# A change to a kernel

A Trainium2 kernel in Tile. Each change is traced through the code before it is run; then its result is given, and at the end why.

## The inputs

From the reference program:

~~~python
D_MODEL = 1024
BATCH = 1
SEQ = 512
DEPTH = 1
POOL_WINDOWS = (2, 4, 8, 16)
POOL_WIDTH = D_MODEL // 2
POOL_GROUP = POOL_WIDTH // len(POOL_WINDOWS)
HEAD_DIM = 64
N_HEADS = (D_MODEL // 2) // HEAD_DIM
N_KV_HEADS = 2
ATTN_WIDTH = N_HEADS * HEAD_DIM
KV_WIDTH = N_KV_HEADS * HEAD_DIM
WINDOW = 128
BLOCK = 128
ROPE_THETA = 500000.0
ROT_DIM = HEAD_DIM // 4
MIX_WIDTH = POOL_WIDTH + ATTN_WIDTH
IN_WIDTH = POOL_WIDTH + ATTN_WIDTH + 2 * KV_WIDTH
D_FF = 2816
EPS = 1e-6
NEG_INF = -1e30
kernel_name = "hybrid_pool_swa_macaron_block"
_drawn_inputs = setup_inputs
def setup_inputs(seed: int = 0) -> dict:
    key = jax.random.key(seed)
    ks = jax.random.split(key, 24)
    f32 = jnp.float32
    def w(k, shape, fan_in):
        return jax.random.normal(k, shape, f32) * fan_in ** -0.5
    def gain(k, n):
        return 1.0 + 0.05 * jax.random.normal(k, (DEPTH, n), f32)
    x = jax.random.normal(ks[0], (BATCH, SEQ, D_MODEL), f32)
    offset = jax.random.randint(ks[1], (BATCH, 1), 0, 4096, jnp.int32)
    positions = offset + jnp.arange(SEQ, dtype=jnp.int32)[None, :]
    return {
        "x": x,
        "positions": positions,
        "ffn1_pre": gain(ks[2], D_MODEL),
        "ffn1_w_gu": w(ks[3], (DEPTH, D_MODEL, 2 * D_FF), D_MODEL),
        "ffn1_w_down": w(ks[4], (DEPTH, D_FF, D_MODEL), D_FF),
        "ffn1_post": gain(ks[5], D_MODEL),
        "mix_pre": gain(ks[6], D_MODEL),
        "w_in": w(ks[7], (DEPTH, D_MODEL, IN_WIDTH), D_MODEL),
        "w_pool": w(ks[8], (DEPTH, len(POOL_WINDOWS), POOL_GROUP, POOL_GROUP), POOL_GROUP),
        "pool_scale": 0.5 + 0.05 * jax.random.normal(ks[9], (DEPTH, POOL_WIDTH), f32),
        "sinks": 0.5 * jax.random.normal(ks[10], (DEPTH, N_HEADS), f32),
        "g_pool": gain(ks[11], POOL_WIDTH),
        "g_attn": gain(ks[12], ATTN_WIDTH),
        "w_out": w(ks[13], (DEPTH, MIX_WIDTH, D_MODEL), MIX_WIDTH),
        "mix_post": gain(ks[14], D_MODEL),
        "ffn2_pre": gain(ks[15], D_MODEL),
        "ffn2_w_gu": w(ks[16], (DEPTH, D_MODEL, 2 * D_FF), D_MODEL),
        "ffn2_w_down": w(ks[17], (DEPTH, D_FF, D_MODEL), D_FF),
        "ffn2_post": gain(ks[18], D_MODEL),
    }
def setup_inputs(seed=0):
    import zlib
    import numpy as np
    out = dict(_drawn_inputs(seed))
    spreads = {}
    factors = {'sinks': 8.0, 'ffn2_post': 3.684}
    for name, (base, spread) in spreads.items():
        noise = np.random.default_rng([zlib.crc32(name.encode()), seed]).standard_normal(out[name].shape)
        drawn = base * np.exp(spread * noise) if base else spread * noise
        out[name] = __import__('jax').numpy.asarray(drawn.astype(out[name].dtype))
    for name, factor in factors.items():
        out[name] = (out[name] * factor).astype(out[name].dtype)
    return out
~~~

## The kernel

This version passes the check below. Parts that the changes do not touch are left out, as marked.

~~~python
from contextlib import ExitStack, contextmanager
import numpy as np
import concourse.bass as bass
import concourse.tile as tile
from concourse import mybir
from concourse._compat import with_exitstack
from concourse.masks import make_identity
F32 = mybir.dt.float32
BF16 = mybir.dt.bfloat16
F32R = mybir.dt.float32r
I32 = mybir.dt.int32
AF = mybir.ActivationFunctionType
ALU = mybir.AluOpType
AX = mybir.AxisListType
PSUM = bass.MemoryType.PSUM
P = 128
S = 512
D = 1024
NT = S // P
KD = D // P
FF = 2816
KF = FF // P
HD = 64
NH = 8
NKV = 2
PW = 512
NG = 4
WINDOWS = (2, 4, 8, 16)
ROT = 16
EPS = 1e-6
NEG = -1e30
CH = 256
NCH = FF // CH
TAIL = 4
PRODUCTS = (1, 5, 6, 3, 7, 2, 4)
BLOCKS = {1: (0, 0), 2: (1, 0), 3: (1, 1)}
CW = 256 + 16 * NG + 8
WB = 6
AB = 8
HB = 24
BIG = 8
AHEAD = 3
LAG = 1
SUMS = 10
WARM = 14
def shape_consts():
    c = np.zeros((P, CW), np.float32)
    i, j = np.arange(P)[:, None], np.arange(2 * P)[None, :]
    diff = i + P - j
    c[:, :256] = np.where((diff >= 0) & (diff < P), 0.0, NEG)
    for g, w in enumerate(WINDOWS):
        n = np.minimum(np.arange(16) + 1, w)
        c[:, 256 + 16 * g : 272 + 16 * g] = (np.float32(w) / n.astype(np.float32))[None, :]
    e = -np.arange(0, ROT, 2, dtype=np.float32) / np.float32(ROT)
    c[:, -8:] = np.power(np.float32(500000.0), e)[None, :]
    return c
# ... lines 57 to 61 left out
):
    nc = tc.nc
    cp = ctx.enter_context(tc.tile_pool(name="cp", bufs=1))
    ap = ctx.enter_context(tc.tile_pool(name="ap", bufs=AB))
    wp = ctx.enter_context(tc.tile_pool(name="wp", bufs=WB))
    wk = ctx.enter_context(tc.tile_pool(name="wk", bufs=3))
    sm = ctx.enter_context(tc.tile_pool(name="sm", bufs=4))
    banks_of, slots_of = {}, {}
    def use_banks(name, bufs):
        if banks_of:
            banks_of["stack"].close()
        banks_of["stack"] = ExitStack()
        banks_of["pool"] = banks_of["stack"].enter_context(
            tc.tile_pool(name=name, bufs=bufs, space=PSUM, reuse_waits="tile")
        )
    def use_slots(name, bufs):
        if slots_of:
            slots_of["stack"].close()
        slots_of["stack"] = ExitStack()
        slots_of["pool"] = slots_of["stack"].enter_context(
            tc.tile_pool(name=name, bufs=bufs, reuse_waits="tile")
        )
# ... lines 84 to 87 left out
    E = mybir.EngineType
    def in_order():
        return tc.manual_schedule(engines={E.PE, E.DVE, E.Activation, E.Pool})
    def bank(name):
        return banks_of["pool"].tile([P, 512], F32, tag="ps", name=name)
    def bank_pair(name):
        return banks_of["pool"].tile([P, 2, 512], F32, tag="pd", name=name)
    def slot(name, shape=(P, 512), dtype=F32):
        return slots_of["pool"].tile(list(shape), dtype, tag="h", name=name)
    def big(name, shape=(P, D)):
        return wk.tile(list(shape), F32, tag="big", bufs=BIG, name=name)
    class Weights:
        def __init__(self):
            self.loads, self.todo, self.raw, self.parts, self.index = [], [], {}, {}, {}
            self.loaded = self.made = 0
            self.run_ahead = 1
            self.hi, self.lo = nc.scalar, nc.vector
            self.open = {}
        def add_load(self, key, src, shape):
            self.loads.append((key, src if isinstance(src, list) else [(slice(0, P), src)], shape))
            return len(self.loads)
        def add(self, name, make, need=None, into=None):
            self.index[name] = len(self.todo)
            self.todo.append((name, need or len(self.loads), make, into))
        def load_to(self, n):
            while self.loaded < min(n, len(self.loads)):
                key, src, shape = self.loads[self.loaded]
                self.raw[key] = big(f"{key}_raw", shape)
                for at, part in src:
                    nc.sync.dma_start(self.raw[key][at], part)
                self.loaded += 1
        def split(self, name, shape):
            hi = wp.tile(list(shape), F32R, tag="hi", name=f"{name}_hi")
            lo = wp.tile(list(shape), F32R, tag="lo", name=f"{name}_lo")
            return hi, lo
        def make_to(self, n):
            while self.made < min(n, len(self.todo)):
# ... lines 125 to 140 left out
                self.made += 1
        def more(self, n):
            self.make_to(self.made + n)
        def put(self, hi, lo):
            self.hi, self.lo = hi, lo
            self.more(1)
        def get(self, name, ahead=AHEAD):
            self.make_to(self.index[name] + 1 + ahead)
            return self.parts[name]
    W = Weights()
    def add_plain(key, src, shape):
        W.add_load(key, src, shape)
        W.add(key, lambda: W.raw[key])
    def add_gate_up(name, w_gu, c):
        def block(m, kh):
            c0 = m * FF + c * CH
            src = w_gu[0, kh * 512 : (kh + 1) * 512, c0 : c0 + CH]
            return src.rearrange("(k p) c -> p k c", p=P)
# ... lines 159 to 177 left out
        def plus(to, x, y):
            nc.vector.tensor_tensor(raw[key[to]], raw[key[x]], raw[key[y]], ALU.add)
            return raw[key[to]]
        def s1():
            raw[key["s1"]] = big(f"{key['s1']}", shape)
            plus("s1", "c", "d")
            plus("c", "a", "c")
            return raw[key["s1"]]
# ... lines 186 to 204 left out
    dram = ctx.enter_context(tc.tile_pool(name="dram", bufs=1, space=bass.MemoryType.DRAM))
    wsums = {
        name: {i: dram.tile([FF // 2, 512], F32, name=f"{name}_t{i}") for i in (5, 6, 7, 4)}
# ... lines 208 to 222 left out
    def add_in(name, c0, w, kk):
        for q in range(KD // kk):
            src = w_in[0, q * kk * P : (q + 1) * kk * P, c0 : c0 + w]
            add_plain(f"{name}{q}", src.rearrange("(k p) c -> p k c", p=P), [P, kk, w])
    xs = [cp.tile([P, D], F32, name=f"x{t}") for t in range(NT)]
    def load_x(t):
        nc.sync.dma_start(xs[t], x[0, t * P : (t + 1) * P, :])
# ... lines 230 to 235 left out
    warm = cp.tile([1, 2], F32, name="warm")
    nc.vector.memset(warm, 0.0)
    nc.scalar.activation(warm, warm, AF.Silu)
    ident = cp.tile([P, P], F32, name="ident")
    make_identity(nc, ident)
    half = cp.tile([P, 1], F32, name="half")
    nc.gpsimd.memset(half, -0.5)
    ones = cp.tile([P, 1], F32, name="ones")
    nc.gpsimd.memset(ones, 1.0)
    rows = wk.tile([12, P], F32, tag="sqs", bufs=2, name="rows")
    cols = cp.tile([P, 12], F32, name="cols")
    COL = {"ps": 0, "gp": 4, "ga": 8}
    def col(nm, k):
        return cols[:, COL[nm] + k : COL[nm] + k + 1]
    add_ffn("f1", ffn1_w_gu, ffn1_w_down)
# ... lines 251 to 268 left out
    def gain(src, name):
        g = big(name)
        nc.sync.dma_start(g, src[0:1, :].to_broadcast([P, D]))
        return g
    def power(ms, name):
        r = sm.tile([P, 1], F32, tag="r", name=f"r_{name}")
        nc.gpsimd.tensor_tensor(r, ms, half, ALU.pow)
        return r
    def mean_square(ss2, eps, name):
        ms = sm.tile([P, 1], F32, tag="ms", name=f"ms_{name}")
        nc.vector.scalar_tensor_tensor(ms, ss2[:, 0:1], eps, ss2[:, 1:2], ALU.add, ALU.add)
        return ms
    def squares(parts, mult, name, split=False):
        ss2 = sm.tile([P, 2], F32, tag="ss2", name=f"ss2_{name}")
        for n in range(2):
            if n == 1 and split:
                junk = wk.tile([P, 512], F32, tag="sg2", bufs=2, name=f"j_{name}{n}")
                nc.vector.tensor_tensor_reduce(
                    junk, parts[n], parts[n], mult * mult, 0.0, ALU.mult, ALU.add, ss2[:, 1:2]
                )
                continue
            junk = wk.tile([P, 512], BF16, tag="junk", bufs=1, name=f"j_{name}{n}")
            nc.scalar.activation(junk, parts[n], AF.Square, scale=mult, accum_out=ss2[:, n : n + 1])
        return ss2
    def mm3(ps, wl, xr, first, last, open_=False):
        (wh, wlo), (xh, xlo) = wl, xr
        nc.tensor.matmul(ps, wh, xh, start=first, stop=False, skip_group_check=open_)
        nc.tensor.matmul(ps, wh, xlo, start=False, stop=False, skip_group_check=open_)
        nc.tensor.matmul(ps, wlo, xh, start=False, stop=last, skip_group_check=open_)
    def act_pair(name, shape=(P, 2, S)):
        hi = ap.tile(list(shape), F32R, tag="ahi", name=f"{name}_hi")
        lo = ap.tile(list(shape), F32R, tag="alo", name=f"{name}_lo")
        return hi, lo
    ROOT = 1.0 / 32.0
    def sizes(t, name, split=False):
        return squares([xs[t][:, :512], xs[t][:, 512:]], ROOT, f"{name}{t}", split)
    def scaled(t, r, g, name, between=lambda: None, xn=None):
        xn = xn or [slot(f"xn_{name}{t}{n}") for n in range(2)]
        for n in range(2):
            at = slice(n * 512, (n + 1) * 512)
            nc.vector.scalar_tensor_tensor(xn[n], xs[t][:, at], r, g[n], ALU.mult, ALU.mult)
            if n == 0:
                between()
        return xn
    def pre_norm(t, g, name, xn=None):
        r = power(mean_square(sizes(t, name), EPS, f"{name}{t}"), f"{name}{t}")
        return scaled(t, r, g, name, xn=xn)
    def transposes(t, xn, xT, name):
        for h in range(2):
            ps = bank(f"tr_{name}{t}{h}")
            for k in range(4):
                nc.tensor.transpose(
                    ps[:, k * P : (k + 1) * P], xn[h][:, k * P : (k + 1) * P], ident
                )
            at = slice(t * P, (t + 1) * P)
            src = ps.rearrange("p (j k t) -> p j k t", j=2, k=2)
            for j in range(2):
                nc.scalar.copy(xT[2 * h + j][0][:, :, at], src[:, j])
            for j in range(2):
                hi, lo = xT[2 * h + j]
                nc.vector.tensor_tensor(
                    lo[:, :, at], src[:, j], hi[:, :, at].bitcast(F32), ALU.subtract
                )
    def halves(g):
        return g[:, :512], g[:, 512:]
    def post_norm(t, parts, tmp, g, scale, name, dst=None):
        ss2 = squares(parts, ROOT / scale, f"{name}{t}")
        r = power(mean_square(ss2, EPS / (scale * scale), f"{name}{t}"), f"{name}{t}")
        for n in range(2):
            at = slice(n * 512, (n + 1) * 512)
            nc.vector.tensor_tensor(tmp[n], parts[n], g[:, at], ALU.mult)
        for n in range(2):
            at = slice(n * 512, (n + 1) * 512)
            nc.vector.scalar_tensor_tensor(xs[t][:, at], tmp[n], r, xs[t][:, at], ALU.mult, ALU.add)
            if dst is not None:
                nc.sync.dma_start(dst[:, at], xs[t][:, at])
    def quarters(name):
        parts = {(kh, th): act_pair(f"{name}b{kh}{th}", (P, 4, 256)) for kh in range(2) for th in range(2)}
        full = {
            (kh, th): [slot(f"{name}f{kh}{th}{q}", (P, 2, 256)) for q in range(2)]
            for kh in range(2) for th in range(2)
        }
        return parts, full
    def turned(t, kh, xn, name):
        ps = bank(f"tr_{name}{t}{kh}")
        for k in range(4):
            nc.tensor.transpose(
                ps[:, k * P : (k + 1) * P], xn[kh][:, k * P : (k + 1) * P], ident
            )
        return ps.rearrange("p (k t) -> p k t", k=4)
    def evacuate(src, t, kh, xq):
        at = slice((t % 2) * P, (t % 2 + 1) * P)
        hi, lo = xq[0][kh, t // 2]
        nc.scalar.mul(hi[:, :, at], src, -1.0)
        nc.vector.scalar_tensor_tensor(
            lo[:, :, at], src, -1.0, hi[:, :, at].bitcast(F32), ALU.mult, ALU.subtract
        )
    def keep(src, t, kh, xq):
        at = slice((t % 2) * P, (t % 2 + 1) * P)
        for q in range(2):
            nc.scalar.mul(xq[1][kh, t // 2][q][:, :, at], src[:, 2 * q : 2 * q + 2, :], -1.0)
    def transposes_ffn(t, xn, xq, name):
        for kh in range(2):
            src = turned(t, kh, xn, name)
            evacuate(src, t, kh, xq)
            keep(src, t, kh, xq)
    def token_sums(xq, name):
# ... lines 376 to 380 left out
        for q in range(2):
            b11, b12, b21, b22 = (full[i][q] for i in ((0, 0), (0, 1), (1, 0), (1, 1)))
            nc.vector.tensor_tensor(b11, b11, b12, ALU.subtract)
            nc.vector.tensor_tensor(b12, b22, b12, ALU.subtract)
            nc.vector.scalar_tensor_tensor(b22, b22, -1.0, b11, ALU.mult, ALU.subtract)
            nc.vector.scalar_tensor_tensor(b21, b21, -1.0, b22, ALU.mult, ALU.subtract)
            sums[q] = {5: b11, 7: b12, 6: b22, 4: b21}
        for p in (5, 6, 7, 4):
            hi, lo = out[p]
            for q in range(2):
                at = (slice(None), slice(2 * q, 2 * q + 2))
                nc.scalar.copy(hi[at], sums[q][p])
                nc.vector.tensor_tensor(lo[at], sums[q][p], hi[at].bitcast(F32), ALU.subtract)
        return out
    def product_late(ps, w, xt, first, last):
        for k in range(4):
            nc.tensor.matmul(ps, w[0][:, k], xt[0][:, k], start=first and k == 0, stop=False)
            nc.tensor.matmul(ps, w[1][:, k], xt[0][:, k], start=False, stop=False)
        for k in range(4):
            nc.tensor.matmul(ps, w[0][:, k], xt[1][:, k], start=False, stop=last and k == 3)
    def product(pair, half, w, xt, first=True, last=True):
        for j in range(2):
            at = slice(j * P, (j + 1) * P)
            for k in range(4):
                mm3(
                    pair[:, j, half], (w[0][:, k, at], w[1][:, k, at]), (xt[0][:, k], xt[1][:, k]),
                    first and k == 0, last and k == 3, True,
                )
    @contextmanager
    def behind(instructions):
        with ExitStack() as stack:
            for ins in instructions:
                stack.enter_context(tc.issue_after(ins))
            yield
    def gate_up(name, xq, hs, between):
        banks = {}
        def block(i):
            th, m, j = i // 4, (i // 2) % 2, i % 2
            if th == 0:
                banks[m, j] = bank(f"{name}_c{m}{j}")
            for kh in range(2):
                between(i, kh)
                product_late(
                    banks[m, j][:, th * 256 : (th + 1) * 256], W.get(f"{name}_c{m}{j}{kh}", 0),
                    xq[0][kh, th], kh == 0, kh == 1,
                )
# ... lines 427 to 431 left out
        xs_ = token_sums(xq, name)
        W.hi, W.lo = nc.scalar, nc.vector
        W.run_ahead = 3
        W.more(2)
        use_slots(f"{name}_blocks", 1)
        pool = slots_of["pool"]
        for g in range(0, NCH, 4):
            nq = min(4, NCH - g)
            hs.append(pool.tile([P, 4, nq, 256], F32, tag=f"h{nq}", bufs=NCH // nq if nq == 4 else 1, name=f"{name}_h{g}"))
        for j in range(2):
            sg = wk.tile([P, 2, 256], F32, tag="sg2", bufs=2, name=f"{name}_s0{j}")
            nc.scalar.activation(sg, banks[0, j].rearrange("p (h t) -> p h t", h=2), AF.Silu, scale=-1.0)
            nc.vector.scalar_tensor_tensor(
                hs[0][:, 2 * j : 2 * j + 2, 0], banks[1, j].rearrange("p (h t) -> p h t", h=2), -1.0,
# ... lines 446 to 448 left out
        def h_of(c):
            return [hs[c // 4][:, half::2, c % 4] for half in range(2)]
# ... lines 451 to 453 left out
        def operand(name):
            with behind(on_act[-LAG:][:1] + on_dve[-LAG:][:1]):
                return W.get(name)
        def multiply(px, h, sg):
            on_dve.append(nc.vector.tensor_tensor(h[0], px[:, :, a], sg[:, :, a], ALU.mult).ins)
            nc.vector.tensor_tensor(h[1], h[1], sg[:, :, b], ALU.mult)
        steps = sum_steps(name, {"f1": ffn1_w_down, "f2": ffn2_w_down}[name])
        def sum_some(c):
            tick = sm.tile([P, 1], F32, tag="r", name=f"{name}_k{c}")[:1]
            then = nc.gpsimd.tensor_copy(tick, hs[(c - 1) // 4][:1, 0, (c - 1) % 4, :1]).ins
            with behind([then]):
                for to, part, op in steps[:SUMS]:
                    nc.gpsimd.dma_start(to, part, accum_op=op, max_dma_last_dim=2048)
            del steps[:SUMS]
        def finish():
            px, w, h, sg = last
            product(px, a, w, xs_[4], False)
            multiply(px, h, sg)
        for c in range(1, NCH):
# ... lines 473 to 476 left out
            sg = wk.tile([P, 2, S], F32, tag="sg2", bufs=2, name=f"{name}_s{c}")
            h = h_of(c)
            product(px, a, operand(f"{nm}1"), xs_[1], last=False)
            on_act.append(nc.scalar.copy(sg[:, :, a], px[:, :, a]).ins)
            if last:
                finish()
# ... lines 483 to 486 left out
            product(py, a, operand(f"{nm}5"), xs_[5], last=False)
            on_act.append(nc.scalar.copy(h[1], py[:, :, a]).ins)
            pz = bank_pair(f"{name}_z{c}")
            product(pz, a, operand(f"{nm}2"), xs_[2])
            on_dve.append(nc.vector.tensor_tensor(sg[:, :, a], pz[:, :, a], sg[:, :, a], ALU.add).ins)
            product(px, a, operand(f"{nm}6"), xs_[6], False, False)
            on_act.append(nc.scalar.copy(sg[:, :, b], px[:, :, a]).ins)
            product(py, a, operand(f"{nm}3"), xs_[3], False)
            on_dve.append(nc.vector.tensor_tensor(sg[:, :, b], py[:, :, a], sg[:, :, b], ALU.add).ins)
            on_act.append(nc.scalar.activation(sg, sg, AF.Silu, scale=-1.0).ins)
            product(px, a, operand(f"{nm}7"), xs_[7], False, False)
            on_dve.append(nc.vector.tensor_tensor(h[1], px[:, :, a], h[1], ALU.add).ins)
            last = (px, operand(f"{nm}4"), h, sg)
        h, sg = last[2:]
        product(pz, b, last[1], xs_[4])
        nc.vector.tensor_tensor(h[1], h[1], sg[:, :, b], ALU.mult)
        on_act.append(nc.scalar.copy(h[0], px[:, :, a]).ins)
        nc.vector.tensor_tensor(h[0], pz[:, :, b], h[0], ALU.add)
        on_dve.append(nc.vector.tensor_tensor(h[0], h[0], sg[:, :, a], ALU.mult).ins)
        use_banks(f"{name}_banks", 8)
        return begin, [on_act[-1], on_dve[-1]]
    def down_proj(name, hs, ends, g_post, between, done):
        forms = {}
        def form(i, g):
            a11, a21, a12, a22 = (hs[g][:, f] for f in range(4))
            if i == 5:
                nc.vector.tensor_tensor(a21, a22, a21, ALU.subtract)
            elif i == 6:
                nc.vector.scalar_tensor_tensor(a11, a21, -1.0, a11, ALU.mult, ALU.subtract)
            elif i == 3:
                nc.vector.scalar_tensor_tensor(a21, a11, -1.0, a12, ALU.mult, ALU.subtract)
            elif i == 7:
                nc.vector.scalar_tensor_tensor(a11, a11, -1.0, a22, ALU.mult, ALU.subtract)
            src = {1: a11, 5: a21, 6: a11, 3: a21, 7: a11, 2: a12, 4: a22}[i]
            hi, lo = act_pair(f"{name}e{i}{g}", src.shape)
            nc.scalar.copy(hi, src)
            nc.vector.tensor_tensor(lo, src, hi.bitcast(F32), ALU.subtract)
            forms[i, g] = hi, lo
        ys, zs_, xs_ = ([bank(f"{name}_{b}{t}") for t in range(2)] for b in "yzx")
        fresh = {1: xs_, 5: ys, 2: zs_}
        into = {**fresh, 6: xs_, 3: ys, 7: xs_, 4: xs_}
        kept = {}
        def multiply(i, n, w, blocks=(0, 1)):
            for q in range(2 * n, min(2 * n + 2, NCH)):
                hh, hl = forms[i, q // 4]
                for t in blocks:
                    at = (slice(None), q % 4, slice(t * P, (t + 1) * P))
                    mm3(
                        into[i][t], (hh[at], hl[at]), tuple(part[:, q % 2] for part in w),
                        i in fresh and q == 0, q == NCH - 1, True,
                    )
        def put_away(i):
            if i in (1, 5):
                kept[i] = wk.tile([P, 2, 512], F32, tag="sg2", bufs=2, name=f"{name}_p{i}")
                for t in range(2):
                    nc.scalar.copy(kept[i][:, t], into[i][t])
            elif i == 6:
                kept[i] = [slots_of["pool"].tile([P, 512], F32, tag="k", bufs=2, name=f"{name}_p6{t}") for t in range(2)]
                for t in range(2):
                    nc.scalar.copy(kept[i][t], xs_[t])
            for t in range(2):
                if i == 3:
                    nc.vector.scalar_tensor_tensor(kept[6][t], ys[t], -1.0, kept[6][t], ALU.mult, ALU.subtract)
                elif i == 7:
                    nc.vector.scalar_tensor_tensor(kept[5][:, t], xs_[t], -1.0, kept[5][:, t], ALU.mult, ALU.subtract)
                elif i == 2:
                    nc.vector.tensor_tensor(kept[1][:, t], zs_[t], kept[1][:, t], ALU.add)
        def normed(t):
            first = kept[1][:, t] if t < 2 else xs_[t - 2]
            second = kept[6][t] if t < 2 else kept[5][:, t - 2]
            dst = out[0, t * P : (t + 1) * P, :] if name == "f2" else None
            tmp = slots_of["pool"].tile([P, 512], F32, tag="k", bufs=2, name=f"{name}_n{t}") if t >= 2 else first
            post_norm(t, [first, second], [tmp, second], g_post, 0.5, f"{name}po", dst)
            done(t)
        NW = (NCH + 1) // 2
# ... lines 562 to 584 left out
        if name == "f1":
            W.run_ahead = 3
            W.more(2)
        for t in range(2):
            for n, w in enumerate(tail):
# ... lines 590 to 592 left out
            if t and name == "f1":
                W.more(2)
            normed(t + 2)
            if t == 0:
# ... lines 597 to 602 left out
    def idle_work(n):
        for _ in range(n):
            nc.tensor.matmul(spare, zero[:, :P], zero, start=True, stop=True)
    idle_work(WARM)
    early = {}
    def size_of(t, split=False):
        early["ss", t] = sizes(t, "a", split)
    def root_of(t):
        early["r", t] = power(mean_square(early["ss", t], EPS, f"a{t}"), f"a{t}")
    def norm(t, between=lambda: None):
        early["x", t] = scaled(t, early["r", t], g1, "a", between)
    def turn_x(t):
        for kh in range(2):
            early[t, kh] = turned(t, kh, early["x", t], "f1")
    def first_steps(i, kh):
        if (i, kh) == (0, 0):
            size_of(0, True)
            root_of(0)
            norm(0, lambda: (size_of(1, True), root_of(1)))
            turn_x(0)
            norm(1)
            turn_x(1)
            for t in range(2):
                for h in range(2):
                    evacuate(early[t, h], t, h, xq)
                    if h == 0:
                        W.put(nc.scalar, nc.gpsimd)
            for _ in range(2):
                W.put(nc.scalar, nc.gpsimd)
            for h in range(2):
                keep(early[0, h], 0, h, xq)
            size_of(2)
            for _ in range(2):
                W.put(nc.vector, nc.vector)
            root_of(2)
            W.put(nc.vector, nc.vector)
            norm(2)
            for h in range(2):
                keep(early[1, h], 1, h, xq)
            size_of(3)
            root_of(3)
            W.put(nc.vector, nc.gpsimd)
            norm(3)
        if (i, kh) == (3, 0):
# ... lines 647 to 659 left out
    at = 0
# ... lines 661 to 667 left out
    cst = cp.tile([P, CW], F32, name="cst")
    nc.sync.dma_start(cst, consts)
    mask = cst[:, :256]
    posi = sm.tile([P, NT], I32, tag="posi", bufs=1, name="posi")
    nc.sync.dma_start(posi, positions.rearrange("o (t p) -> p (o t)", p=P))
    posf = sm.tile([P, NT], F32, tag="posf", bufs=1, name="posf")
# ... lines 674 to 676 left out
    TR = [P, NT, 8]
    def trig(name):
        return cp.tile(TR, F32, name=name)
    ang, kk, red, cosT, sinT = (trig(n) for n in ("ang", "kk", "red", "cosT", "sinT"))
    nc.vector.tensor_tensor(
        ang, posf[:, :, None].to_broadcast(TR), cst[:, None, CW - 8 :].to_broadcast(TR), ALU.mult
    )
    MAGIC = 12582912.0
# ... lines 685 to 687 left out
    c3 = float(np.float32(two_pi - c1 - c2))
    nc.vector.tensor_scalar(kk, ang, float(1.0 / two_pi), MAGIC, ALU.mult, ALU.add)
    nc.vector.tensor_scalar(kk, kk, MAGIC, None, ALU.subtract)
    nc.vector.scalar_tensor_tensor(red, kk, -c1, ang, ALU.mult, ALU.add)
    nc.vector.scalar_tensor_tensor(red, kk, -c2, red, ALU.mult, ALU.add)
    nc.vector.scalar_tensor_tensor(red, kk, -c3, red, ALU.mult, ALU.add)
    nc.vector.tensor_scalar(red, red, 3.1415925, -3.1415925, ALU.min, ALU.max)
    nc.scalar.activation(sinT, red, AF.Sin)
    nc.vector.tensor_scalar(kk, red, -1.0, None, ALU.mult)
    nc.vector.tensor_tensor(kk, kk, red, ALU.max)
    nc.vector.tensor_scalar(kk, kk, -1.0, float(np.pi / 2), ALU.mult, ALU.add)
    nc.scalar.activation(cosT, kk, AF.Sin)
    late.close()
    snk = cp.tile([P, NH], F32, name="snk")
    nc.sync.dma_start(snk, sinks[0:1, :].to_broadcast([P, NH]))
    xT2 = []
    xns = {}
    def done1(t):
        xn = ap.tile([P, 2, 512], F32, tag=("ahi", "alo")[t % 2], name=f"xn_b{t}")
        xns[t] = pre_norm(t, g3, "b", [xn[:, n] for n in range(2)])
    def between1(t):
        if t == 0:
            xT2.extend(act_pair(f"xT2_{i}") for i in range(4))
        transposes(t, xns[t], xT2, "mx")
    pcols = bank("pcols")
    nc.tensor.transpose(pcols[:, :12], rows, ident[:12, :12])
    nc.vector.tensor_copy(cols, pcols[:, :12])
    nc.vector.tensor_tensor(cols[:, 4:8], cols[:, 0:4], cols[:, 4:8], ALU.mult)
    down_proj("f1", hs, ends, g2, between1, done1)
    def project(ps, t, nm, per):
        for k in range(KD):
            xh, xl = xT2[k // 2]
            at = (slice(None), k % 2, slice(t * P, (t + 1) * P))
            w = W.get(f"{nm}{k // per}", 0)
            mm3(ps, (xh[at], xl[at]), (w[0][:, k % per], w[1][:, k % per]), k == 0, k == KD - 1)
    kTh, kTl = slot("kTh", dtype=F32R), slot("kTl", dtype=F32R)
    vh, vl = slot("vh", (P, NT, P), F32R), slot("vl", (P, NT, P), F32R)
    zs, qT, scored, probs, ra, ds, outs = {}, {}, {}, {}, {}, {}, {}
    osq = {}
    def qkv_block(t, between):
        pq = bank(f"pq{t}")
        project(pq, t, "wq", 2)
        between()
        pkv = bank(f"pkv{t}")
        project(pkv[:, :256], t, "wkv", 4)
        z = big(f"z{t}", (P, 768))
        zs[t] = (z, pq, pkv)
    def qkv_out(t):
# ... lines 736 to 739 left out
        )
        nc.scalar.copy(z[:, 512:], pkv[:, :256])
        nc.scalar.copy(vh[:, t], z[:, 640:])
        rot = z[:, :640].rearrange("p (h d) -> p h d", d=HD)[:, :, :ROT]
        rot = rot.rearrange("p h (a f) -> p h a f", a=2)
        RS = [P, NH + NKV, 2, 8]
        a = wk.tile(RS, F32, tag="ra", bufs=1, name=f"ra{t}")
        b = wk.tile(RS, F32, tag="rb", bufs=1, name=f"rb{t}")
        nc.gpsimd.tensor_tensor(a, rot, cosT[:, t, None, None, :].to_broadcast(RS), ALU.mult)
        nc.gpsimd.tensor_tensor(b, rot, sinT[:, t, None, None, :].to_broadcast(RS), ALU.mult)
        nc.gpsimd.tensor_tensor(rot[:, :, 0], a[:, :, 0], b[:, :, 1], ALU.subtract)
        nc.gpsimd.tensor_tensor(rot[:, :, 1], a[:, :, 1], b[:, :, 0], ALU.add)
        nc.gpsimd.tensor_tensor(vl[:, t], z[:, 640:], vh[:, t].bitcast(F32), ALU.subtract)
    def turn(t):
        z, _, _ = zs.pop(t)
        pk, pq = bank(f"tk{t}"), bank(f"tq{t}")
        at = slice(t * P, (t + 1) * P)
        nc.tensor.transpose(pk[:, :P], z[:, 512:640], ident)
        for j in range(4):
            nc.tensor.transpose(pq[:, j * P : (j + 1) * P], z[:, j * P : (j + 1) * P], ident)
        nc.scalar.copy(kTh[:, at], pk[:, :P])
        nc.vector.tensor_tensor(kTl[:, at], pk[:, :P], kTh[:, at].bitcast(F32), ALU.subtract)
        qh, ql = slot(f"qh{t}", dtype=F32R), slot(f"ql{t}", dtype=F32R)
        nc.scalar.copy(qh, pq)
        nc.vector.tensor_tensor(ql, pq, qh.bitcast(F32), ALU.subtract)
        qT[t] = (qh, ql)
    def scores(t):
        qh, ql = qT.pop(t)
        nk = 256 if t else 128
        k0 = (t - 1) * P if t else 0
        banks = []
        for v in range(NKV):
            rows = slice(HD * v, HD * (v + 1))
            ka = (rows, slice(k0, k0 + nk))
            for i in range(2):
                ps = bank(f"s{t}{v}{i}")
                for j in range(2):
                    qa = (rows, slice((2 * i + j) * P, (2 * i + j + 1) * P))
                    mm3(ps[:, j * 256 : j * 256 + nk], (qh[qa], ql[qa]), (kTh[ka], kTl[ka]), True, True)
                banks.append(ps)
        scored[t] = (banks, nk)
    def tops(t, parts=(0, 1)):
        if 0 in parts:
            banks, nk = scored[t]
            m = sm.tile([P, NH], F32, tag="m", bufs=2, name=f"m{t}")
            scored[t] = (banks, nk, m, [])
        banks, nk, m, sc = scored[t]
        for i in range(2 * parts[0], 2 * parts[-1] + 2):
            st = slot(f"st{t}{i}", (P, 2, 256))
            for j in range(2):
                h = 2 * i + j
                nc.vector.tensor_tensor_reduce(
                    st[:, j, :nk], banks[i][:, j * 256 : j * 256 + nk], mask[:, 256 - nk :], 1.0,
                    snk[:, h : h + 1], ALU.add, ALU.max, m[:, h : h + 1],
                )
                sc.append(st[:, j, :nk])
        if 1 not in parts:
            return
        nm = sm.tile([P, NH], F32, tag="nm", bufs=2, name=f"nm{t}")
        nc.vector.tensor_scalar(nm, m, -1.0, None, ALU.mult)
        es = sm.tile([P, NH], F32, tag="es", bufs=2, name=f"es{t}")
        nc.vector.tensor_tensor(es, snk, nm, ALU.add)
        scored[t] = (sc, nm, es)
    def exps(t, half):
        if half == 0:
            sc, nm, es = scored[t]
            nc.scalar.activation(es, es, AF.Exp)
            ls = sm.tile([P, NH], F32, tag="ls", bufs=2, name=f"ls{t}")
            scored[t] = (sc, nm, es, ls)
        sc, nm, es, ls = scored[t]
        for h in range(4 * half, 4 * half + 4):
            nc.scalar.activation(
                sc[h], sc[h], AF.Exp, bias=nm[:, h : h + 1], accum_out=ls[:, h : h + 1]
            )
    def normalise(t):
        sc, _, es, ls = scored.pop(t)
        nc.vector.tensor_tensor(ls, ls, es, ALU.add)
        nc.vector.reciprocal(ls, ls)
        for h in range(NH):
            nc.vector.tensor_scalar(sc[h], sc[h], ls[:, h : h + 1], None, ALU.mult)
        probs[t] = sc
        outs[t] = slot(f"o{t}", (P, 4, P))
    def turn_probs(t, v):
        parts = []
        for kb in range(2 if t else 1):
            pt = bank(f"pt{t}{v}{kb}")
            for j in range(4):
                nc.tensor.transpose(
                    pt[:, j * P : (j + 1) * P], probs[t][4 * v + j][:, kb * P : (kb + 1) * P], ident
                )
            ph, pl = slot(f"ph{t}{v}{kb}", dtype=F32R), slot(f"pl{t}{v}{kb}", dtype=F32R)
            nc.scalar.copy(ph, pt)
            nc.vector.tensor_tensor(pl, pt, ph.bitcast(F32), ALU.subtract)
            parts.append((ph, pl))
        probs[t, v] = parts
    def values(t, v):
        po = bank(f"o{t}{v}")
        parts = probs.pop((t, v))
        for kb, pp_ in enumerate(parts):
            va = (slice(None), t - len(parts) + 1 + kb, slice(v * HD, (v + 1) * HD))
            mm3(po[:HD, :], (vh[va], vl[va]), pp_, kb == 0, kb == len(parts) - 1)
        o = outs[t]
        nc.scalar.copy(o[v * HD : (v + 1) * HD], po[:HD, :].rearrange("p (j t) -> p j t", j=4))
        if v == 1:
            osq[t] = wk.tile([P, 4, P], F32, tag="sg2", bufs=2, name=f"osq{t}")
            nc.scalar.activation(osq[t], o, AF.Square)
            (nc.vector if t == 3 else nc.gpsimd).tensor_tensor(
                o, o, cols[:, 8:12, None].to_broadcast([P, 4, P]), ALU.mult
            )
    def attn_out(t):
        o = outs[t]
        at = slice(t * P, (t + 1) * P)
        sqs = wk.tile([P, P], F32, tag="sqs", bufs=2, name=f"osqs{t}")
        nc.vector.tensor_reduce(sqs, osq[t].rearrange("p k t -> p t k"), AX.X, ALU.add)
        osq[t] = sqs
        for i in range(2):
            hi, lo = yT[2 + i]
            nc.scalar.copy(hi[:, :, at], o[:, 2 * i : 2 * i + 2, :])
            nc.vector.tensor_tensor(
                lo[:, :, at], o[:, 2 * i : 2 * i + 2, :], hi[:, :, at].bitcast(F32), ALU.subtract
            )
    def attn_rms(t):
        pss = bank(f"oss{t}")
        nc.tensor.matmul(pss[:, 0:1], osq.pop(t), ones, start=True, stop=True)
        r = sm.tile([P, 1], F32, tag="ra", name=f"ra{t}")
        ms = sm.tile([P, 1], F32, tag="ms", name=f"msa{t}")
        nc.vector.tensor_scalar(ms, pss[:, 0:1], 1.0 / PW, EPS, ALU.mult, ALU.add)
        nc.gpsimd.tensor_tensor(r, ms, half, ALU.pow)
        ra[t] = r
    def pool_in(g):
        ps = bank(f"pu{g}")
        for k in range(KD):
            wh, wl = W.get(f"wu{k // 2}", 0)
            at = (slice(None), k % 2, slice(g * P, (g + 1) * P))
            xh, xl = xT2[k // 2]
            mm3(ps, (wh[at], wl[at]), (xh[:, k % 2], xl[:, k % 2]), k == 0, k == KD - 1)
            if k == KD // 2 - 1:
                yield
        ds[g] = ps
        yield
    def pool_sums(g):
        u = slot(f"u{g}")
        nc.scalar.copy(u, ds[g])
        win = big(f"win{g}", (P, 2, S))
        cur = u
        for i in range(g + 1):
            n = 1 << i
            nxt = win[:, i % 2]
            nc.gpsimd.tensor_tensor(nxt[:, n:], cur[:, n:], cur[:, : S - n], ALU.add)
            nc.gpsimd.tensor_copy(nxt[:, :n], cur[:, :n])
            cur = nxt
        nc.gpsimd.tensor_tensor(
            cur[:, :16], cur[:, :16], cst[:, 256 + 16 * g : 272 + 16 * g], ALU.mult
        )
        ds[g] = (cur, u)
    def pool_mid(g):
        cur, u = ds[g]
        nc.vector.scalar_tensor_tensor(u, cur, 1.0 / WINDOWS[g], u, ALU.mult, ALU.subtract)
        dh, dl = slot(f"dh{g}", dtype=F32R), slot(f"dl{g}", dtype=F32R)
        nc.vector.tensor_copy(dh, u)
        nc.vector.tensor_tensor(dl, u, dh.bitcast(F32), ALU.subtract)
        ds[g] = (dh, dl)
    def pool_out(g, first=False):
        py = bank(f"py{g}")
        mm3(py, (wph[:, g], wpl[:, g]), ds.pop(g), True, True)
        hi, lo = yT[g // 2]
        sc = col("gp", g)
        nc.scalar.activation(hi[:, g % 2], py, AF.Copy, scale=sc)
        sq = sqp if first else wk.tile([P, S], F32, tag="sg2", bufs=2, name=f"sqp{g}")
        nc.scalar.activation(sq, py, AF.Square, scale=col("ps", g))
        nc.vector.scalar_tensor_tensor(
            lo[:, g % 2], py, sc, hi[:, g % 2].bitcast(F32), ALU.mult, ALU.subtract
        )
        if not first:
            nc.vector.tensor_tensor(sqp, sqp, sq, ALU.add)
    wpr = wk.tile([P, NG, P], F32, tag="sg2", bufs=2, name="wpr")
    nc.sync.dma_start(wpr, w_pool[0].rearrange("g c d -> c g d"))
    wph, wpl = slot("wph", (P, NG, P), F32R), slot("wpl", (P, NG, P), F32R)
    yT = [None, None] + [act_pair(f"yT{i}") for i in (2, 3)]
    pi = [pool_in(g) for g in range(NG)]
    def run(g):
        next(pi[g])
    def mixer():
        nc.scalar.copy(wph, wpr)
        nc.gpsimd.tensor_tensor(wpl, wpr, wph.bitcast(F32), ALU.subtract)
        qkv_block(0, lambda: None)
        qkv_out(0)
        transposes(2, xns[2], xT2, "mx")
        qkv_block(1, lambda: transposes(3, xns[3], xT2, "mx"))
        qkv_out(1)
        turn(0)
        W.run_ahead = 2
        W.lo = nc.gpsimd
        qkv_block(2, lambda: (scores(0), tops(0), turn(1), exps(0, 0), exps(0, 1)))
        qkv_out(2)
        normalise(0)
        qkv_block(3, lambda: (W.more(2), scores(1), tops(1), turn(2), exps(1, 0)))
        W.more(2)
        turn_probs(0, 0)
        turn_probs(0, 1)
        exps(1, 1)
        qkv_out(3)
        run(3)
        normalise(1)
        scores(2)
        run(3)
        tops(2)
        pool_sums(3)
        values(0, 0)
        values(0, 1)
        turn(3)
        exps(2, 0)
        turn_probs(1, 0)
        attn_out(0)
        run(2)
        scores(3)
        exps(2, 1)
        tops(3, (0,))
        values(1, 0)
        turn_probs(1, 1)
        normalise(2)
        tops(3, (1,))
        run(2)
        values(1, 1)
        pool_sums(2)
        W.hi = nc.vector
        turn_probs(2, 0)
        attn_out(1)
        exps(3, 0)
        pool_mid(3)
        run(1)
        W.more(1)
        attn_rms(0)
        values(2, 0)
        turn_probs(2, 1)
        exps(3, 1)
        normalise(3)
        run(1)
        pool_sums(1)
        yT[0:2] = [act_pair(f"yT{i}") for i in (0, 1)]
        pool_out(3, True)
        values(2, 1)
        turn_probs(3, 0)
        attn_rms(1)
        attn_out(2)
        W.more(1)
        pool_mid(2)
        run(0)
        values(3, 0)
        turn_probs(3, 1)
        run(0)
        pool_sums(0)
        W.more(2)
        pool_out(2)
        values(3, 1)
        pool_mid(1)
# ... lines 996 to 999 left out
    def pool_rms():
        pss = bank("pss")
        for t in range(NT):
            nc.tensor.matmul(
                pss[:, t : t + 1], sqp[:, t * P : (t + 1) * P], ones, start=True, stop=True
            )
        msp = sm.tile([P, NT], F32, tag="msp", bufs=1, name="msp")
        nc.vector.tensor_scalar(msp, pss[:, :NT], 1.0 / PW, EPS, ALU.mult, ALU.add)
        nc.gpsimd.tensor_tensor(rpt, msp, half.to_broadcast([P, NT]), ALU.pow)
    rpt = sm.tile([P, NT], F32, tag="rpt", bufs=1, name="rpt")
    hm = {(t, n): slot(f"hm{t}{n}") for n in range(2) for t in range(NT)}
    g4 = gain(mix_post, "g4")
    g5 = halves(gain(ffn2_pre, "g5"))
    def gather(t, n, grp):
        ps = bank(f"po{n}{t}{grp}")
        at = slice(t * P, (t + 1) * P)
        for i in range(4):
            k = 4 * grp + i
            yh, yl = yT[k // 2]
            wh, wl = W.get(f"wo{n}{k // 2}", 0)
            mm3(
                ps, (yh[:, k % 2, at], yl[:, k % 2, at]), (wh[:, k % 2], wl[:, k % 2]), i == 0, i == 3,
            )
        return ps
    sums = {t: sm.tile([P, 2], F32, tag="mss", name=f"mss{t}") for t in range(NT)}
    def attn_part(t, n, ps):
        nc.scalar.activation(hm[t, n], ps, AF.Copy, scale=ra[t])
    def pool_part(t, n, ps, between=lambda: None):
        nc.vector.scalar_tensor_tensor(hm[t, n], ps, rpt[:, t : t + 1], hm[t, n], ALU.mult, ALU.add)
        junk = wk.tile([P, 512], BF16, tag="junk", bufs=1, name=f"j_mo{n}{t}")
        nc.scalar.activation(junk, hm[t, n], AF.Square, scale=ROOT, accum_out=sums[t][:, n : n + 1])
        between()
        nc.gpsimd.tensor_tensor(hm[t, n], hm[t, n], g4[:, n * 512 : (n + 1) * 512], ALU.mult)
    later, xq2 = {}, []
    def root_late(t):
        later["r", t] = power(mean_square(later["ss", t], EPS, f"c{t}"), f"c{t}")
    def normed(t):
        later["x", t] = scaled(t, later["r", t], g5, "c")
    def turn_late(t):
        for kh in range(2):
            later[t, kh] = turned(t, kh, later["x", t], "f2")
        for kh in range(2):
            evacuate(later[t, kh], t, kh, xq2)
    def keep_late(t):
        for kh in range(2):
            keep(later[t, kh], t, kh, xq2)
    def output():
        W.hi, W.lo = nc.vector, nc.gpsimd
        W.run_ahead = 1
        for t in range(3):
            attn_part(t, 0, gather(t, 0, 1))
            if t:
                pool_out(2 - t)
        last = gather(3, 0, 1)
        attn_rms(3)
        attn_part(3, 0, last)
        pool_rms()
        W.lo = nc.vector
        W.more(2)
        for t in range(NT):
            if t == 1:
                W.more(2)
            pool_part(t, 0, gather(t, 0, 0))
        W.more(2)
        for t in range(NT):
            attn_part(t, 1, gather(t, 1, 1))
            if t == 2:
                xq2.extend(quarters("f2"))
            if t >= 2:
                turn_late(t - 2)
            if t:
                later["ss", t - 1] = sizes(t - 1, "c")
            if t >= 2:
                keep_late(t - 2)
            pool_part(t, 1, gather(t, 1, 0), (lambda: root_late(t - 1)) if t else (lambda: None))
            if t:
                normed(t - 1)
            rr = power(mean_square(sums[t], EPS, f"mo{t}"), f"mo{t}")
            for n in range(2):
                at = slice(n * 512, (n + 1) * 512)
                nc.vector.scalar_tensor_tensor(
                    xs[t][:, at], hm[t, n], rr, xs[t][:, at], ALU.mult, ALU.add
                )
    def last_steps(i, kh):
        if (i, kh) == (0, 0):
            mixer()
            output()
            later["ss", 3] = sizes(3, "c")
            W.put(nc.vector, nc.vector)
            W.put(nc.vector, nc.gpsimd)
            root_late(3)
            W.put(nc.vector, nc.vector)
            normed(3)
            W.put(nc.vector, nc.gpsimd)
        if (i, kh) == (1, 0):
            turn_late(2)
            keep_late(2)
        if (i, kh) == (3, 0):
            turn_late(3)
            keep_late(3)
    hs2 = []
    ends = gate_up("f2", xq2, hs2, last_steps)
    g6 = gain(ffn2_post, "g6")
    down_proj("f2", hs2, ends, g6, lambda t: None, lambda t: None)
_INS = [
    "x", "positions", "ffn1_pre", "ffn1_w_gu", "ffn1_w_down", "ffn1_post", "mix_pre", "w_in",
    "w_pool", "pool_scale", "sinks", "g_pool", "g_attn", "w_out", "mix_post", "ffn2_pre",
    "ffn2_w_gu", "ffn2_w_down", "ffn2_post",
]
def kernel(**inputs):
    import concourse.bacc as _bacc
    from concourse.bass_utils import run_bass_kernel_spmd as _run
    nc = _bacc.Bacc("TRN2", target_bir_lowering=False, num_devices=1, dynamic_dma_scratch_size=1024)
    arrays, args = {}, []
    for name in _INS:
        a = np.ascontiguousarray(inputs[name])
        arrays[f"in_{name}"] = a
        args.append(nc.dram_tensor(f"in_{name}", a.shape, mybir.dt.from_np(a.dtype), kind="ExternalInput").ap())
    c = shape_consts()
    arrays["shape_consts"] = c
    args.append(nc.dram_tensor("shape_consts", c.shape, F32, kind="ExternalInput").ap())
    args.append(nc.dram_tensor("out_0", (1, S, D), F32, kind="ExternalOutput").ap())
    with tile.TileContext(nc, schedule_with_timeline_sim=True) as tc:
        with tc.manual_schedule(engines={mybir.EngineType.PE}):
            trunk_layer(tc, *args)
# ... lines 1125 to 1127 left out
~~~

## The check

Each version is built for the chip and then run in the instruction-level simulator with its race detector on. The run must end, and the outputs must be finite and agree with the reference within bounds. A version can fail by a data race, a semaphore race, a deadlock, NaN or inf, wrong values, a read of memory that it has not written, or a refusal by the build. The simulator fills memory that was never written with NaN and refuses most reads of bytes that still belong to an earlier tile. Tile gives a tile its slot at its first write; tiles of one tag take their slots in the order in which the code first writes them, while other ready work may be reordered; a deadlock over slots is found when the kernel is built.

## Change 1, to the kernel above

~~~diff
--- before.py
+++ after.py
@@ -816,7 +816,10 @@
         nc.vector.tensor_tensor(ls, ls, es, ALU.add)
         nc.vector.reciprocal(ls, ls)
         for h in range(NH):
-            nc.vector.tensor_scalar(sc[h], sc[h], ls[:, h : h + 1], None, ALU.mult)
+            if h < 4:
+                nc.vector.tensor_scalar(sc[h], sc[h], ls[:, h : h + 1], None, ALU.mult)
+            else:
+                nc.scalar.activation(sc[h], sc[h], AF.Copy, scale=ls[:, h : h + 1])
         probs[t] = sc
         outs[t] = slot(f"o{t}", (P, 4, P))
     def turn_probs(t, v):
@@ -843,24 +846,19 @@
         if v == 1:
             osq[t] = wk.tile([P, 4, P], F32, tag="sg2", bufs=2, name=f"osq{t}")
             nc.scalar.activation(osq[t], o, AF.Square)
-            (nc.vector if t == 3 else nc.gpsimd).tensor_tensor(
-                o, o, cols[:, 8:12, None].to_broadcast([P, 4, P]), ALU.mult
-            )
     def attn_out(t):
         o = outs[t]
         at = slice(t * P, (t + 1) * P)
-        sqs = wk.tile([P, P], F32, tag="sqs", bufs=2, name=f"osqs{t}")
-        nc.vector.tensor_reduce(sqs, osq[t].rearrange("p k t -> p t k"), AX.X, ALU.add)
-        osq[t] = sqs
-        for i in range(2):
-            hi, lo = yT[2 + i]
-            nc.scalar.copy(hi[:, :, at], o[:, 2 * i : 2 * i + 2, :])
-            nc.vector.tensor_tensor(
-                lo[:, :, at], o[:, 2 * i : 2 * i + 2, :], hi[:, :, at].bitcast(F32), ALU.subtract
-            )
+        for k in range(4):
+            hi, lo = (part[:, k % 2, at] for part in yT[2 + k // 2])
+            g = col("ga", k)
+            nc.scalar.activation(hi, o[:, k], AF.Copy, scale=g)
+            nc.vector.scalar_tensor_tensor(lo, o[:, k], g, hi.bitcast(F32), ALU.mult, ALU.subtract)
     def attn_rms(t):
         pss = bank(f"oss{t}")
-        nc.tensor.matmul(pss[:, 0:1], osq.pop(t), ones, start=True, stop=True)
+        sq = osq.pop(t)
+        for k in range(4):
+            nc.tensor.matmul(pss[:, 0:1], sq[:, k], ones, start=k == 0, stop=k == 3)
         r = sm.tile([P, 1], F32, tag="ra", name=f"ra{t}")
         ms = sm.tile([P, 1], F32, tag="ms", name=f"msa{t}")
         nc.vector.tensor_scalar(ms, pss[:, 0:1], 1.0 / PW, EPS, ALU.mult, ALU.add)
@@ -896,7 +894,7 @@
         cur, u = ds[g]
         nc.vector.scalar_tensor_tensor(u, cur, 1.0 / WINDOWS[g], u, ALU.mult, ALU.subtract)
         dh, dl = slot(f"dh{g}", dtype=F32R), slot(f"dl{g}", dtype=F32R)
-        nc.vector.tensor_copy(dh, u)
+        nc.scalar.copy(dh, u)
         nc.vector.tensor_tensor(dl, u, dh.bitcast(F32), ALU.subtract)
         ds[g] = (dh, dl)
     def pool_out(g, first=False):
@@ -962,7 +960,7 @@
         run(2)
         values(1, 1)
         pool_sums(2)
-        W.hi = nc.vector
+        W.lo = nc.vector
         turn_probs(2, 0)
         attn_out(1)
         exps(3, 0)
@@ -1029,7 +1027,7 @@
         junk = wk.tile([P, 512], BF16, tag="junk", bufs=1, name=f"j_mo{n}{t}")
         nc.scalar.activation(junk, hm[t, n], AF.Square, scale=ROOT, accum_out=sums[t][:, n : n + 1])
         between()
-        nc.gpsimd.tensor_tensor(hm[t, n], hm[t, n], g4[:, n * 512 : (n + 1) * 512], ALU.mult)
+        nc.vector.tensor_tensor(hm[t, n], hm[t, n], g4[:, n * 512 : (n + 1) * 512], ALU.mult)
     later, xq2 = {}, []
     def root_late(t):
         later["r", t] = power(mean_square(later["ss", t], EPS, f"c{t}"), f"c{t}")
@@ -1044,7 +1042,7 @@
         for kh in range(2):
             keep(later[t, kh], t, kh, xq2)
     def output():
-        W.hi, W.lo = nc.vector, nc.gpsimd
+        W.hi, W.lo = nc.scalar, nc.vector
         W.run_ahead = 1
         for t in range(3):
             attn_part(t, 0, gather(t, 0, 1))
@@ -1054,7 +1052,6 @@
         attn_rms(3)
         attn_part(3, 0, last)
         pool_rms()
-        W.lo = nc.vector
         W.more(2)
         for t in range(NT):
             if t == 1:
@@ -1063,6 +1060,8 @@
         W.more(2)
         for t in range(NT):
             attn_part(t, 1, gather(t, 1, 1))
+            if t < 2:
+                W.more(2)
             if t == 2:
                 xq2.extend(quarters("f2"))
             if t >= 2:
@@ -1085,12 +1084,12 @@
             mixer()
             output()
             later["ss", 3] = sizes(3, "c")
-            W.put(nc.vector, nc.vector)
-            W.put(nc.vector, nc.gpsimd)
             root_late(3)
-            W.put(nc.vector, nc.vector)
+            W.put(nc.scalar, nc.gpsimd)
             normed(3)
-            W.put(nc.vector, nc.gpsimd)
+            W.put(nc.scalar, nc.vector)
+            W.put(nc.scalar, nc.gpsimd)
+            W.put(nc.scalar, nc.vector)
         if (i, kh) == (1, 0):
             turn_late(2)
             keep_late(2)
~~~

### Trace

1. Hunks in order.
 - `normalise`: heads 4 to 7 scale `sc[h]` on ScalarE instead of VectorE.
 - `values`: the gain multiply on `o` goes.
 - `attn_out`: the reduce into tag `sqs` goes; the gain is applied while `yT[2]`, `yT[3]` are written.
 - `attn_rms`: four accumulating matmuls read `osq[t]` (tag `sg2`, bufs=2).
 - `pool_mid`: `dh` is written by ScalarE.
 - `mixer`: `W.lo = nc.vector` replaces `W.hi = nc.vector`.
 - `pool_part`: the `g4` multiply moves to VectorE.
 - `output`: the weight engines change, and `W.more(2)` is added at t=0 and t=1 of the second loop (tags `hi`, `lo`, bufs `WB = 6`).
 - `last_steps`: four `W.put` calls remain, with new engines and places.

2. `normalise`. `nc.scalar.activation(sc[h], sc[h], AF.Copy, scale=ls[:, h : h + 1])` has an SBUF source and a [P,1] fp32 scale, which the Trainium skill's ScalarE page allows as a pointer operand. `ls` comes from `nc.vector.reciprocal(ls, ls)` before it, and Tile tracks that dependency. The value is the same product. `turn_probs` reads every head afterwards. Closed.

3. Gain and squares. Formerly `osq[t]` was the square of `o` before the gain, and it still is. For k=0..3, `g = col("ga", k)` is `cols[:, 8+k]`, the column that the broadcast `cols[:, 8:12]` used. `hi` = `part[:, k % 2, at]` of `yT[2 + k // 2]`: k=0 gives yT[2] row 0, k=1 row 1, k=2 yT[3] row 0, k=3 row 1. That matches the old `2*i : 2*i+2`. `lo` = o·g − hi, all [P,128]. Is the unscaled `o` read elsewhere? Only `attn_out` reads it in the printed lines. Closed on values.

4. `attn_rms`. Each `sq[:, k]` is [128,128] and `ones` is [128,1]; start at k=0 and stop at k=3 sum four partial column sums into `pss[:, 0:1]`. That equals the old reduce followed by one matmul. One group is open in its bank. Closed.

5. Does the longer life of `osq[t]` exhaust `sg2`? Two slots. `wpr` is freed by the wph/wpl writes at the head of `mixer`. osq0 is written at `values(0, 1)` and osq1 at `values(1, 1)`: both slots are full. `attn_rms(0)` frees osq0 before `values(2, 1)` writes osq2. `attn_rms(1)` frees osq1 before `pool_out(2)` takes its `sq`, which the add into `sqp` frees. `values(3, 1)` then takes osq3 beside osq2. `attn_part(2, ...)` needs `ra[2]`, so `attn_rms(2)` was called before `output`, and osq2's slot serves `pool_out(1)` and then `pool_out(0)`. It fits if `sqp` lives outside `sg2`; its definition is left out.

6. `pool_mid` and `pool_part`. `dh` in F32R is written by ScalarE as `qh` and `kTh` are. The `g4` multiply has SBUF operands on VectorE, after the Square that reads `hm`. The next reader is the update of `xs[t]` on VectorE, a tracked dependency. Closed.

7. Weight counts; does the added `W.more` fit in `WB = 6`? The body of `make_to` is partly left out, so the count uses the printed calls. By the end of the projections wq (4) and wkv (2) are made. In `mixer` the calls are 2+2+1+1+2 = 8: wu0..3 and four of the `wo` weights. `wo` has eight, four per n, since `gather` indexes `wo{n}{k // 2}` with k up to 7.

8. In `output`: the first `W.more(2)` follows the group-1 gathers of n=0, so two slots are free and two n=1 weights are made. At t=1 of the next loop two more are made: live are wo00, wo01 and four wo1x, which is 6. After that loop wo00 and wo01 are free, and `W.more(2)` makes the first two `f2_c` items.

9. Now the added calls. The four wo1x weights stay in use until t=3: `gather(3, 1, 1)` reads wo12 and wo13, and `gather(3, 1, 0)` reads wo10 and wo11. At t=0 the added call makes c items 3 and 4, at t=1 items 5 and 6. How many slots is that? A c item named by m, j, kh is 4×128 columns, 2 KiB; a `wo` tile [P,2,512] is 4 KiB. `first_steps` makes eight items by `W.put` before the first product, so c items appear to share tiles in pairs (`into`, `W.open`). Six items then need at least three tiles, and 4 + 3 = 7 > 6. Keyed by (m, kh) the need is at least 4 + 3 = 7.

10. Would waiting resolve it? At t=1 the `hi` write is on ScalarE (`W.hi` = nc.scalar) and `lo` on VectorE. Both need a slot that only `gather(3, 1, 1)` or later frees on TensorE. Before that gather, t=2 calls `turn_late(0)`, whose transposes read `later["x", 0]`. That comes from `normed(0)`, issued at t=1 after the added call, and from `sizes(0, "c")` on ScalarE, also after it. With these engines in program order (`in_order`, use left out), ScalarE and VectorE wait for TensorE, and TensorE waits for `normed(0)`. That is a cycle.

11. Was the passing version free of it? Its next makes after the pair in step 8 were the four `W.put` calls after `output()`, when all four wo1x were released. They needed no slot held by a later gather. The new puts reach ten items, four c tiles plus two, which is 6, so the total fits at the end and only the t=1 placement overflows.

12. Engine names in `W.put(nc.scalar, nc.gpsimd)` occur in `first_steps`, with SBUF raw tiles. Closed.

13. Weighing. Arithmetic, operand rules and `sg2` close. The slot cycle at the t=1 `W.more(2)` is the main fault, found while scheduling. It rests on how the left-out lines pack c items and on in-order ScalarE and VectorE streams. The forecast is a deadlock over the `hi`/`lo` slots.

Verdict before the run: it deadlocks (chance of passing: 35 in 100).

### Result

The version deadlocked.

~~~text
DeadlockException: Deadlock detected!
Tile f2_c10_hi_5306 (needed by I-5308, InstTensorCopy from kernel.py::136) is waiting for a slot of tag 'hi' of pool 'wp' (bufs=6); all of that tag's slots are held by f2_c00_hi_5239, f2_c01_hi_5243, wo10_hi_5174, wo11_hi_5180, wo12_hi_5145, wo13_hi_5151.
If the tiles on a line above must be live at the same time, raise bufs= for their tag or give some of them another tag.
  line 1121, in kernel: with tile.TileContext(nc, schedule_with_timeline_sim=True) as tc:
~~~

## Trying a fix

Steps 9 and 10 found this: f2_c00, f2_c01 and wo10 to wo13 hold all six hi slots when the t=1 W.more(2) first writes f2_c10_hi. The repair must keep f2_c10 until wo12 and wo13 are released; the t=0 call opened no tile.

~~~diff
--- before.py
+++ after.py
@@ -1061,5 +1061,5 @@
         for t in range(NT):
             attn_part(t, 1, gather(t, 1, 1))
-            if t < 2:
+            if t == 0:
                 W.more(2)
             if t == 2:
~~~

The pair made at t=0 likely fills the other halves of f2_c00 and f2_c01, so six tiles stay live. The four puts then open f2_c10 and f2_c11 after output, when all wo1x gathers are issued: eight items, likely four tiles. That is the count first_steps makes for f1. The remaining risk is a later slot wait or a wrong engine among left-out lines, which the first deadlock could hide; it weighs little. Chance of passing: 83 in 100.

The patched version passed the check.

The pass confirms that the t=1 request was the fault; the patched version was not run on a chip. The patch cures it and gives up one prefetched pair: the puts reach eight items. The pair could likely follow `gather(3, 1, 1)` at t=3, when wo12 and wo13 are released. The "must" of the try is too strict: the request need only come after the work on which a release of the slots depends. That t=0 opens no tile is inferred from the left-out `make_to`, and the message fits it.

## Why change 1 failed

The deciding rule comes from the check's text and the code: Tile gives a tile its slot at its first write, and where all slots of the tag are held, that write waits until one is released. On an engine kept in program order, the wait can end only if the releasing work needs nothing issued behind that write. Before the change, the third loop of `output` held no `W.more`, and the weights that its `gather` calls name were already made, so no split waited there.

On a chip. The build stops while the instructions are being ordered, so no program exists and nothing reaches a chip.

The trace in hindsight. Steps 9 and 10 decided it. The last option of step 9, a tile for each m and kh, agrees with the printed `block(m, kh)`; the pass alone does not show it, since a tile for each m and j would fit in six slots as well.

Step 1 is false in "the second loop": the added `W.more(2)` stands in the third loop of `output`, and the second already had one at t=1.

Step 3 is false in "Only `attn_out` reads it": `nc.scalar.activation(osq[t], o, AF.Square)` in `values` reads `o` too, harmlessly.

Step 8's "two slots are free" undercounts: with only wo00 and wo01 still live, four of the six are free, as its own later total of 6 needs.

Step 9 rested on a guess about packing from the left-out `make_to` lines, and step 10 on ScalarE and VectorE in program order, since the use of `in_order` is not printed. Step 5 left `sqp` open and inferred the place of `attn_rms(2)`; the patched version keeps those edits, so `sg2` fits in the build. The ten-item total of step 11 was not run: the patched version reaches eight items by the last put.

To carry over. When a tile's first write is added or moved earlier, count the tag's live tiles at that point by their last reader. If every slot is held, check whether the work that releases one depends, even through other engines, on anything issued after that write on an engine kept in program order.
